# A change to a kernel

A Trainium2 kernel in raw Bass. Each change is traced through the code before it is run; then its result is given, and at the end why.

## The inputs

From the reference program:

~~~python
D_MODEL = 1024
BATCH = 1
SEQ = 1024
DEPTH = 1
ATTN_HEADS = 8
KV_HEADS = 2
HEAD_DIM = 64
ATTN_WIDTH = ATTN_HEADS * HEAD_DIM
KV_WIDTH = KV_HEADS * HEAD_DIM
CONV_CHANNELS = D_MODEL - ATTN_WIDTH
MIX_WIDTH = ATTN_WIDTH + CONV_CHANNELS
IN_WIDTH = ATTN_WIDTH + 2 * KV_WIDTH + 2 * CONV_CHANNELS
CONV_KERNEL = 31
WINDOW = 128
BLOCK = 128
ROPE_THETA = 10000.0
PEER_HEADS = 8
N_KEYS = 128
N_EXPERTS = N_KEYS * N_KEYS
PEER_QDIM = 256
PEER_TOPK = 16
PEER_BLOCK = 128
EPS = 1e-6
NEG = -1e30
kernel_name = "hymba_conformer_swa_peer_block"
_drawn_inputs = setup_inputs
def setup_inputs(seed: int = 0) -> dict:
    key = jax.random.key(seed)
    ks = jax.random.split(key, 20)
    f32 = jnp.float32
    L = DEPTH
    def gain(k, n):
        return (1.0 + 0.02 * jax.random.normal(k, (L, n), f32))
    return {
        "x": jax.random.normal(ks[0], (BATCH, SEQ, D_MODEL), f32),
        "norm_mix_g": gain(ks[1], D_MODEL),
        "w_in": jax.random.normal(ks[2], (L, D_MODEL, IN_WIDTH), f32) * D_MODEL ** -0.5,
        "conv_w": jax.random.normal(ks[3], (L, CONV_KERNEL, CONV_CHANNELS), f32) * CONV_KERNEL ** -0.5,
        "conv_b": 0.02 * jax.random.normal(ks[4], (L, CONV_CHANNELS), f32),
        "conv_ln_g": gain(ks[5], CONV_CHANNELS),
        "conv_ln_b": 0.02 * jax.random.normal(ks[6], (L, CONV_CHANNELS), f32),
        "attn_sinks": 0.5 * jax.random.normal(ks[7], (L, ATTN_HEADS), f32),
        "attn_out_g": gain(ks[8], ATTN_WIDTH),
        "conv_out_g": gain(ks[9], CONV_CHANNELS),
        "w_out": jax.random.normal(ks[10], (L, MIX_WIDTH, D_MODEL), f32) * (0.5 * MIX_WIDTH ** -0.5),
        "norm_ffn_g": gain(ks[11], D_MODEL),
        "peer_w_q": jax.random.normal(ks[12], (L, D_MODEL, PEER_HEADS * PEER_QDIM), f32) * D_MODEL ** -0.5,
        "peer_sub_keys": jax.random.normal(ks[13], (L, PEER_HEADS, 2, N_KEYS, PEER_QDIM // 2), f32) * (PEER_QDIM // 2) ** -0.5,
        "peer_u": jax.random.normal(ks[14], (L, N_EXPERTS, D_MODEL), f32) * D_MODEL ** -0.5,
        "peer_v": jax.random.normal(ks[15], (L, N_EXPERTS, D_MODEL), f32) * 0.5,
        "final_norm_g": (1.0 + 0.02 * jax.random.normal(ks[16], (D_MODEL,), f32)),
    }
def setup_inputs(seed=0):
    import zlib
    import numpy as np
    out = dict(_drawn_inputs(seed))
    spreads = {}
    factors = {'conv_ln_b': 2.792,
     'attn_sinks': 8.0,
     'attn_out_g': 2.986,
     'conv_out_g': 2.864,
     'final_norm_g': 2.86}
    for name, (base, spread) in spreads.items():
        noise = np.random.default_rng([zlib.crc32(name.encode()), seed]).standard_normal(out[name].shape)
        drawn = base * np.exp(spread * noise) if base else spread * noise
        out[name] = __import__('jax').numpy.asarray(drawn.astype(out[name].dtype))
    for name, factor in factors.items():
        out[name] = (out[name] * factor).astype(out[name].dtype)
    return out
~~~

## The kernel

This version passes the check below. Parts that the changes do not touch are left out, as marked.

~~~python
from contextlib import ExitStack
import concourse.bass as bass
from concourse import mybir
P = 128
D = 1024
T = 1024
DK = D // P
NT = T // P
HEADS, KVH, HD = 8, 2, 64
GQ = HEADS // KVH
CONV = 512
CC = CONV // P
# ... lines 13 to 15 left out
NKEY = 128
# ... lines 17 to 20 left out
HALF = T // 2
HT = HALF // P
SUB = 32
HOT = 8
HQ = HOT // 4
BLOCKS = P // HOT
# ... lines 27 to 47 stand in the diff
CH_GATE = (0, 2, 10, 12)
# ... lines 49 to 57 left out
G_EPS = CW + CC * TAPS
G_PI = G_EPS + 1
G_END = G_PI + 1
# ... lines 61 to 63 left out
BF16 = mybir.dt.bfloat16
# ... lines 65 to 74 stand in the diff
    early = ExitStack()
    def sb(name, shape, dt=F32, where=ctx):
        return where.enter_context(nc.sbuf_tensor(name, shape, dt))
    def at(offset, name, shape, dt=F32):
        with ExitStack() as there:
            if offset:
                there.enter_context(nc.sbuf_tensor(f"below_{name}", [P, offset // 4], F32))
            return there.enter_context(nc.sbuf_tensor(name, shape, dt))
    def sem(name):
        return ctx.enter_context(nc.semaphore(name))
    with ctx:
        con = sb("con", [P, C_COS])
        par = sb("par", [P, G_END])
        small = sb("small", [P, 64])
        iota2 = sb("iota2", [P, NKEY, 2], BF16)
        acc = sb("acc", [P, NT, D], where=early)
# ... lines 91 to 110 left out
        HN, MID = 32768, 65536
# ... lines 112 to 117 left out
        xh = [at(MID + 40960, "xh0", [P, DK, HALF], F32R), at(MID + 90592, "xh1", [P, DK, HALF], F32R)]
        xl = [at(MID + 57344, "xl0", [P, DK, HALF], F32R), at(MID + 106976, "xl1", [P, DK, HALF], F32R)]
        i16p = at(MID + 74208, "i16p", [P, NT, HP, TOPK, 2], BF16)
# ... lines 121 to 127 stand in the diff
        hsel = at(MID + 2048, "hsel", [P, HT, P])
        selI = at(MID + 4096, "selI", [P, HT, BLOCKS, 2, HOT], BF16)
# ... lines 130 to 139 left out
        idsE = at(MID + 38912, "idsE", [P, HT, P], U32)
# ... lines 141 to 163 stand in the diff
            st = s16[:, i, :, :].rearrange("p (h s) k -> p h s k", s=2)
# ... lines 165 to 168 left out
        def flat(t):
            return t[:, :, :].rearrange("p n k -> p (n k)")
        def bank2(b):
            return ps[:, b:b + 2, :].rearrange("p b n -> p (b n)")
# ... lines 173 to 178 left out
        def sems(names):
            return [sem(n) for n in names.split()]
# ... lines 181 to 187 left out
        ao_root, ao_rec, ao_scaled, ao_t, ao_mixed, at_ready, at_added = sems(
            "ao_root ao_rec ao_scaled ao_t ao_mixed at_ready at_added")
        wo_ready, h_ready, h_root, h_rec, h_scaled, h_t, hnT_ready = sems(
            "wo_ready h_ready h_root h_rec h_scaled h_t hnT_ready")
# ... lines 192 to 202 stand in the diff
        hot_eq, hot_plain, hot_scaled, gp_ready, gp_free = sems("hot_eq hot_plain hot_scaled gp_ready gp_free")
        gates_out = [sem("gates_out0"), sem("gates_out1")]
        xh_ready, xl_ready = sem("xh_ready"), sem("xl_ready")
        u_in = [sem(f"u_in{k}") for k in range(2)]
# ... lines 207 to 209 left out
        hp_ready, gelu_ready, w_ready, wh_ready, wl_ready = sems("hp_ready gelu_ready w_ready wh_ready wl_ready")
        op_ready, op_free = sems("op_ready op_free")
        f_root, f_ready, fg_in = sems("f_root f_ready fg_in")
# ... lines 213 to 220 left out
        def _(sp):
# ... lines 222 to 235 left out
            sp.dma_start(acc[:, HT:NT, :], x[HALF:T, :].rearrange("(n p) d -> p n d", p=P)).then_inc(x_in[1], 16)
            def load_wq(m):
# ... lines 238 to 254 stand in the diff
                             gbuf[m % 2][:, :, :].rearrange("p (g c) t -> p g (c t)", c=GC)).then_inc(gates_out[m % 2], 16)
# ... lines 256 to 260 left out
            load_x(0)
            load_x(1)
            for m in range(3, HP):
# ... lines 264 to 285 stand in the diff
                for c in range(GC):
                    n = g * GC + c
                    if not first or c >= 2:
# ... lines 289 to 291 left out
                    if not first or c >= VR:
                        sp.wait_ge(vh_ready, n - VR + 1)
                        sp.wait_ge(vl_ready, n - VR + 1)
                    sp.dma_start(v_raw[:, c % VR, :], v_tab[g * GC + c]).then_inc(v_in[c], 16)
                    if c == (0 if first else 1):
# ... lines 297 to 309 stand in the diff
            sp.wait_ge(f_out, 16 * NT)
        @block.gpsimd
        def _(pool):
# ... lines 313 to 316 left out
            for c in (0, 2):
# ... lines 318 to 323 left out
                for k in range(1, TAPS):
# ... lines 325 to 327 left out
                    nc.gpsimd.tensor_tensor(y, y, tap[:, k % 2, :], ALU.add)
                pool.drain()
                pool.sem_inc(conv_pool, 1)
            for m in range(HP):
# ... lines 332 to 357 stand in the diff
                n, k = divmod(q, P)
# ... lines 359 to 379 stand in the diff
                act.wait_ge(xT_in[k], 16)
# ... lines 381 to 404 left out
            def copy_part(j):
                act.wait_ge(part_ready, j + 1)
                t0 = j % 2 * HALF
# ... lines 408 to 496 left out
            def copy_query(m, half):
                act.wait_ge(q_ready, 2 * m + half + 1)
                if m >= 2:
                    act.wait_ge(ks_ready, 2 * (m - 2) + half + 1)
                nc.scalar.copy(qc[:, m % 2, half * HALF:(half + 1) * HALF], ps[:, 2 * (m % 2) + half, :]).then_inc(q_copied, 1)
            for m in range(HP):
                for half in range(2):
# ... lines 504 to 530 stand in the diff
                i, b = divmod(n, BLOCKS)
                m = n * HOT // SUB
                if b * HOT % SUB == 0 and m >= 2:
                    act.wait_ge(gates_out[m % 2], m // 2 * 16)
                for e in range(HQ):
# ... lines 536 to 592 stand in the diff
                    act.wait_ge(v_in[c], 16 * (g + 1))
                    nc.scalar.copy(vh[:, c, :], v_raw[:, c % VR, :]).then_inc(vh_ready, 1)
                    act.wait_ge(hp_ready, n + 1)
                    if not first or c >= 2:
                        act.wait_ge(wl_ready, n - 1)
# ... lines 598 to 605 stand in the diff
                        split_u(g + 1, c - 2)
            def final_squares(n):
                nc.scalar.activation(fjunk[:, :], acc[:, n, :], ACT.Square, accum_out=small[:, n:n + 1])
                act.drain()
            def final_root(n0, n1):
                nc.scalar.activation(small[:, 8 + n0:8 + n1], small[:, n0:n1], ACT.Sqrt, bias=par[:, G_EPS:G_PI],
                                     scale=1.0 / D).then_inc(f_root, 1)
            group(0, first=True)
# ... lines 614 to 627 stand in the diff
                final_root(HT + t, HT + t + 1)
        @block.vector
        def _(dve):
# ... lines 631 to 789 left out
            def pick(p, step):
# ... lines 791 to 849 left out
                elif step == 10:
                    dve.wait_ge(exp_ready, p + 1)
                    nc.vector.tensor_reduce(den[:, 1, :], best[:, :, :], AX.X, ALU.add)
                    dve.drain()
# ... lines 854 to 861 stand in the diff
                elif step in (12, 13):
                    rows = picks[:, :, :, :, :, :].rearrange("p d h c a e -> p (d h c) (a e)")
                    for n in (TOPK, TOPK // 2) if step == 12 else (TOPK // 4, TOPK // 8):
# ... lines 865 to 867 left out
                    if step == 13:
                        last.then_inc(sel_ready, 1)
                        if i < HT:
                            dve.drain()
                            nc.vector.scalar_tensor_tensor(out=idf[:, :], in0=sel3[:, 0, :], scalar=float(NKEY),
# ... lines 873 to 879 stand in the diff
                nc.vector.tensor_tensor(lx[hb % 2][:, :, :], xraw[:, hb % 2, :, :], hx[hb % 2][:, :, :].bitcast(F32),
                                        ALU.subtract).then_inc(lx_ready, 1)
            def mark(i, b):
                n = i * BLOCKS + b
                if b == 0:
                    dve.wait_ge(selT_ready, i + 1)
# ... lines 886 to 909 stand in the diff
                dve.wait_ge(uh_ready, n + 1)
# ... lines 911 to 937 stand in the diff
                    nc.vector.tensor_tensor(vl[:, c, :], v_raw[:, c % VR, :], vh[:, c, :].bitcast(F32),
                                            ALU.subtract).then_inc(vl_ready, 1)
                    if c == 0:
                        dve.wait_ge(g_in, 16 * (g + 1))
                    dve.wait_ge(gelu_ready, m + 1)
# ... lines 943 to 976 stand in the diff
                dve.drain()
# ... lines 978 to 992 stand in the diff
# ... lines 993 to 1150 left out
            def key_scores(m):
                for half in range(2):
# ... lines 1153 to 1155 left out
                    for n in range(HT):
                        t0 = half * HALF + n * P
# ... lines 1158 to 1173 left out
            for m in range(HP):
                query(m)
                if m:
# ... lines 1177 to 1183 stand in the diff
                    pe.wait_ge(ks_free, HP)
                for d in range(3):
                    last = nc.tensor.transpose(ps[:, 4, d * P:(d + 1) * P], sel3[:, d, :], ident)
                last.then_inc(selT_ps, 1)
            def hot_block(n):
                b = n % BLOCKS
                pe.wait_ge(hot_plain, n + 1 + RAW)
                pe.wait_ge(hot_scaled, n + 1 + RAW)
# ... lines 1192 to 1225 stand in the diff
                    pe.wait_ge(ul_ready, n + 1)
                    pe.wait_ge(uh_ready, n + 1)
                    if not first or c >= 2:
# ... lines 1229 to 1246 left out
                pe.wait_ge(wl_ready, g * GC + GC)
                for k in range(2):
                    second(k, [GC - 1]).then_inc(op_ready, 1)
                for k in range(2, 8):
# ... lines 1251 to 1258 stand in the diff
_INS = ["x", "norm_mix_g", "w_in", "conv_w", "conv_b", "conv_ln_g", "conv_ln_b", "attn_sinks", "attn_out_g",
        "conv_out_g", "w_out", "norm_ffn_g", "peer_w_q", "peer_sub_keys", "peer_u", "peer_v", "final_norm_g"]
def constants():
# ... lines 1262 to 1266 left out
    half = HD // 2
    for m in range(P):
        first = m % HD < half
# ... lines 1270 to 1279 left out
def kernel(**inputs):
# ... lines 1281 to 1284 left out
    def rows(m):
        return m.reshape(m.shape[0] // P, P, -1).transpose(1, 0, 2)
# ... lines 1287 to 1297 left out
    uX = a["peer_u"][0].reshape(NB, WIDTH, DK, P).transpose(0, 3, 2, 1)
# ... lines 1299 to 1317 left out
~~~

## The check

Each version is built for the chip and then run in the instruction-level simulator with its race detector on. The run must end, and the outputs must be finite and agree with the reference within bounds. A version can fail by a data race, a semaphore race, a deadlock, NaN or inf, wrong values, a read of memory that it has not written, or a refusal by the build. The simulator fills memory that was never written with NaN and refuses most reads of bytes that still belong to an earlier tile. The race detector takes semaphore waits and drains, with what follows from them, as order. Queue order serves between TensorE's matmuls and transposes, except in the row-tile case below; on another engine it does not order a compute instruction's write after an earlier compute instruction's read, whatever the distance. It also counts as data races, when nothing orders them, two engines on one PSUM bank and 32-partition quadrant, reads included; two matmuls from different row tiles of one tiling mode into one bank and quadrant; and two Pool instructions in which different Q7 cores both read or both write the same 16 partitions, the cores being counted from each operand's start partition. A wait on an engine's compute instruction covers its earlier compute instructions. Most reads of SBUF or PSUM bytes last written under another tensor's name are refused, padding included.

## Change 1, to the kernel above

~~~diff
--- before.py
+++ after.py
@@ -27,21 +27,24 @@
 RAW = 4
 ROWS = 2
 ROWS_CREDIT = ROWS * HQ
-BANKS = 4
+BANKS = 2
 WIDE = 4
 NCAND = WIDE * TOPK + (TOPK - WIDE) * WIDE
 STEPS_PICK = 14
-PICK_STEPS = 4
-PICKED = list(range(NT // 2, NT)) + list(range(NT // 2))
-TURN_AT = [STEPS_PICK * (i + 1) // (2 * PICK_STEPS) for i in range(NT // 2)]
+PT = 2
+PICKED = [4, 0, 5, 6, 7, 1, 2, 3]
+TURNED = [p for p in range(NT) if PICKED[p] >= HT]
 GC = 4
 NG = NKEY // GC
 NB = NKEY // 4
 WIDTH = 4 * P
 KH = DK // 2
 PITCH = NKEY * P
-HOT_FROM = NB
-HOTS = 2
+HALVES = 2 * NB
+HOT_SPAN = 3
+EARLY_ROWS = 96
+EARLY_CHUNKS = 8
+ROWS_FROM = 12
 VS = 8
 VR = 2
 PER_GROUP = P // (NG // HT)
@@ -65,10 +68,17 @@
 ALU = mybir.AluOpType
 ACT = mybir.ActivationFunctionType
 AX = mybir.AxisListType
+def picks_done(hb):
+    return min(NT * STEPS_PICK, NT * STEPS_PICK * (hb + 1) // HALVES)
+def half_of_step(k):
+    return next(hb for hb in range(HALVES) if picks_done(hb) > k)
+def share(total, parts, n):
+    return total * n // parts
 def decoder_block(nc, x, xT, w_in, w_out, w_q, keysT, uT, uX, v_tab, consts, params, final_g, out):
     gates = nc.dram_tensor("gates", (NG, P, HALF // SUB, GC, SUB), F32, kind="Internal").ap()
-    hidden = nc.dram_tensor("hidden", (HALF, PITCH), F32, kind="Internal").ap()
-    hidden_items = hidden.rearrange("t (e o) -> (t e) o", o=1)
+    hidden = [nc.dram_tensor(f"hidden{p}", (PT * P, PITCH), F32, kind="Internal").ap() for p in range(HT // PT)]
+    hidden_items = [h.rearrange("t (e o) -> (t e) o", o=1) for h in hidden]
+    x_rows = nc.dram_tensor("x_rows", (2, P, DK, HALF), F32, kind="Internal").ap()
     h_rows = nc.dram_tensor("h_rows", (P, NT, D), F32, kind="Internal").ap()
     v_rows = v_tab.rearrange("a b d -> (a b) d")
     ctx = ExitStack()
@@ -121,7 +131,7 @@
         wqbuf = at(MID + 123360, "wqbuf", [P, 2, DK, P])
         wqh = at(MID + 131552, "wqh", [P, 2, DK, P], F32R)
         xraw = at(HN, "xraw", [P, 2, KH, WIDTH])
-        hst = at(HN + 16384, "hst", [P, HT, WIDTH])
+        hst = at(HN + 16384, "hst", [P, 2 * PT, WIDTH])
         hx = [at(HN + 24576, "hx0", [P, KH, WIDTH], F32R), at(MID + 8192, "hx1", [P, KH, WIDTH], F32R)]
         lx = [at(MID + 82400, "lx0", [P, KH, WIDTH], F32R), at(MID + 123360, "lx1", [P, KH, WIDTH], F32R)]
         gA = at(MID, "gA", [P, HT, P])
@@ -141,23 +151,22 @@
         picks = at(MID + 131552, "picks", [P, 2, PH, TOPK // 2, TOPK, 2], BF16)
         sel3 = at(MID + 139744, "sel3", [P, 3, P])
         idf = at(MID + 2048, "idf", [P, P])
-        gbuf = [at(MID + 16384, "gbuf0", [P, NKEY, SUB]), at(16384, "gbuf1", [P, NKEY, SUB])]
-        marks = [at(offset, f"marks{k}", [P, RAW // 2, 2, HOT // 2, NKEY, 2], BF16)
-                 for k, offset in enumerate((MID + 131552, MID + 74208))]
+        gbuf = [at(MID + 90592, "gbuf0", [P, NKEY, SUB]), at(16384, "gbuf1", [P, NKEY, SUB])]
+        marks = at(MID + 106976, "marks", [P, RAW, 2, HOT // 2, NKEY, 2], BF16)
         hot = at(0, "hot", [P, ROWS, 2, HOT, P])
-        vring = [at(offset, f"vring{k}", [P, D]) for k, offset in enumerate(
-            (HN + 8192, HN + 12288, HN + 16384, HN + 20480, MID + 16384, MID + 20480, MID + 127456, MID + 4096))]
+        vring = [at(MID + offset, f"vring{k}", [P, D]) for k, offset in enumerate(
+            (16384, 20480, 24576, 28672, 32768, 74208, 78304, 131552))]
         u_raw = at(HN, "u_raw", [P, 2, D])
         uh = at(HN + 24576, "uh", [P, 2, DK, P], F32R)
-        ul = at(MID + 131552, "ul", [P, 2, DK, P], F32R)
-        v_raw = at(MID + 8192, "v_raw", [P, VR, D])
-        wh = at(MID + 24576, "wh", [P, GC, HALF], F32R)
-        hg = at(MID + 32768, "hg", [P, 2, HALF])
+        ul = at(MID + 82400, "ul", [P, 2, DK, P], F32R)
+        v_raw = at(HN + 8192, "v_raw", [P, VR, D])
+        wh = at(MID + 8192, "wh", [P, GC, HALF], F32R)
+        hg = at(MID + 135648, "hg", [P, 2, HALF])
         vh = at(MID + 40960, "vh", [P, GC, D], F32R)
         vl = at(MID + 57344, "vl", [P, GC, D], F32R)
-        gt = at(MID + 74208, "gt", [P, HALF // SUB, GC, SUB])
-        wl = at(MID + 82400, "wl", [P, GC, HALF], F32R)
-        fg = at(MID + 123360, "fg", [P, D])
+        gt = at(HN + 16384, "gt", [P, HALF // SUB, GC, SUB])
+        wl = at(MID + 123360, "wl", [P, GC, HALF], F32R)
+        fg = at(MID + 90592, "fg", [P, D])
         fjunk = at(HN, "fjunk", [P, D])
         ps = ctx.enter_context(nc.psum_tensor("ps", [P, 8, 512], F32))
         def candidate_sums(i):
@@ -192,11 +201,12 @@
         q_ready, q_copied, ks_ready, ks_free, wqh_ready, wql_ready = sems("q_ready q_copied ks_ready ks_free wqh_ready wql_ready")
         xraw_in = [sem("xraw_in0"), sem("xraw_in1")]
         hx_ready, lx_ready, x_half, h1_ready, h1_free = sems("hx_ready lx_ready x_half h1_ready h1_free")
-        hst_out = [sem(f"hst_out{n}") for n in range(HT)]
+        hst_out = [sem(f"hst_out{n}") for n in range(2 * PT)]
         best_ready, exp_ready, sel_ready, selT_ps, selT_ready = sems("best_ready exp_ready sel_ready selT_ps selT_ready")
         ids_ready = sem("ids_ready")
-        el_in = sem("el_in")
+        el_in = [sem("el_in0"), sem("el_in1")]
         act_ready, wA_ready = sems("act_ready wA_ready")
+        x_out, x_back = sems("x_out x_back")
         rows_out, rows_in = sem("rows_out"), [sem("rows_in0"), sem("rows_in1")]
         v_got = [sem(f"v_got{k}") for k in range(VS)]
         cb_done, a_done = sems("cb_done a_done")
@@ -238,17 +248,20 @@
                 if m >= 2:
                     sp.wait_ge(wql_ready, m - 1)
                 sp.dma_start(wqbuf[:, m % 2, :, :], w_q[m]).then_inc(wq_in_slot[m % 2], 16)
-            def load_x(hb):
-                if hb >= 2:
-                    sp.wait_ge(lx_ready, hb - 1)
+            def load_x(H):
+                if H >= 2:
+                    sp.wait_ge(lx_ready, H - 1)
                 else:
                     sp.wait_ge(xl_ready, 2 * DK)
-                sp.dma_start(xraw[:, hb % 2, :, :],
-                             uX[hb // 2, :, hb % 2 * KH:(hb % 2 + 1) * KH, :]).then_inc(xraw_in[hb % 2], 16)
-            def store_hidden(b):
-                for n in range(HT):
-                    sp.wait_ge(h1_free, b * HT + n + 1)
-                    sp.dma_start(hidden[n * P:(n + 1) * P, b * WIDTH:(b + 1) * WIDTH], hst[:, n, :]).then_inc(hst_out[n], 16)
+                hb = H % HALVES
+                sp.dma_start(xraw[:, H % 2, :, :],
+                             uX[hb // 2, :, hb % 2 * KH:(hb % 2 + 1) * KH, :]).then_inc(xraw_in[H % 2], 16)
+            def store_hidden(B):
+                b = B % NB
+                for n in range(PT):
+                    sp.wait_ge(h1_free, B * PT + n + 1)
+                    sp.dma_start(hidden[B // NB][n * P:(n + 1) * P, b * WIDTH:(b + 1) * WIDTH],
+                                 hst[:, B % 2 * PT + n, :]).then_inc(hst_out[B % 2 * PT + n], 16)
             def write_gates(m):
                 sp.wait_ge(gp_free, (m + 1) * (SUB // 4) + BANKS)
                 sp.dma_start(gates[:, :, m, :, :].rearrange("g p c t -> p g (c t)"),
@@ -264,22 +277,30 @@
                 load_wq(m)
             sp.wait_ge(h_scaled, NT)
             sp.dma_start(h_rows[:, :, :], acc[:, :, :]).then_inc(rows_out, 16)
-            for b in range(NB):
-                for hb in (2 * b + 2, 2 * b + 3):
-                    if hb < 2 * NB:
-                        load_x(hb)
-                store_hidden(b)
-                if 2 * b >= HOT_FROM:
-                    write_gates(b - HOT_FROM // 2)
-            sp.wait_ge(lx_ready, 2 * NB)
+            for B in range(2 * NB):
+                for H in (2 * B + 2, 2 * B + 3):
+                    if H < 2 * HALVES:
+                        load_x(H)
+                if B == 1:
+                    sp.dma_start(x_rows[0], xh[1][:, :, :].bitcast(F32)).then_inc(x_out, 16)
+                    sp.dma_start(x_rows[1], xl[1][:, :, :].bitcast(F32)).then_inc(x_out, 16)
+                store_hidden(B)
+                for m in range(HALF // SUB):
+                    if NB + (HOT_SPAN * SUB // HOT * (m + 1) - 1) // DK + 1 == B:
+                        write_gates(m)
+                if B == NB + HOT_SPAN * HT * BLOCKS // DK + 1:
+                    for b in range(2):
+                        sp.wait_ge(gates_out[b], 16 * (HALF // SUB // 2))
+                    sp.wait_ge(gp_ready, HT * BLOCKS * HQ + ROWS_CREDIT)
+                    for half in (1, 0):
+                        sp.dma_start(acc[:, half * HT:(half + 1) * HT, :],
+                                     h_rows[:, half * HT:(half + 1) * HT, :]).then_inc(rows_in[half], 16)
+                    sp.wait_ge(hot_scaled, HT * BLOCKS + RAW)
+                    sp.dma_start(xh[1][:, :, :].bitcast(F32), x_rows[0]).then_inc(x_back, 16)
+                    sp.dma_start(xl[1][:, :, :].bitcast(F32), x_rows[1]).then_inc(x_back, 16)
             for c in range(2):
+                sp.wait_ge(lx_ready, 2 * HALVES)
                 sp.dma_start(u_raw[:, c, :], uT[c]).then_inc(u_in[c], 16)
-            for b in range(2):
-                sp.wait_ge(gates_out[b], 16 * (HALF // SUB // 2))
-            sp.wait_ge(gp_ready, HT * BLOCKS * HQ + ROWS_CREDIT)
-            def load_rows(half):
-                sp.dma_start(acc[:, half * HT:(half + 1) * HT, :],
-                             h_rows[:, half * HT:(half + 1) * HT, :]).then_inc(rows_in[half], 16)
             def load_gates(g):
                 sp.dma_start(gt[:, :, :, :], gates[g]).then_inc(g_in, 16)
             def load_group(g, first=False):
@@ -297,13 +318,13 @@
                         if not first:
                             sp.wait_ge(w_ready, g * GC)
                         load_gates(g)
-            sp.wait_ge(h1_ready, NB * HT)
+            for n in range(2 * PT):
+                sp.wait_ge(hst_out[n], 16 * NB)
             load_group(0, first=True)
-            load_rows(1)
-            load_rows(0)
-            sp.dma_start(fg[:, :], final_g.partition_broadcast(P)).then_inc(fg_in, 16)
             for g in range(1, NG):
                 load_group(g)
+            sp.wait_ge(hp_ready, NKEY)
+            sp.dma_start(fg[:, :], final_g.partition_broadcast(P)).then_inc(fg_in, 16)
             for n in range(NT):
                 sp.wait_ge(f_ready, n + 1)
                 sp.dma_start(out[n * P:(n + 1) * P, :], acc[:, n, :]).then_inc(f_out, 16)
@@ -332,26 +353,26 @@
                 pool.wait_ge(wqh_ready, m + 1)
                 nc.gpsimd.tensor_tensor(wql[:, m % 2, :, :], wqbuf[:, m % 2, :, :], wqh[:, m % 2, :, :].bitcast(F32),
                                         ALU.subtract).then_inc(wql_ready, 1)
-            pool.sem_inc(hot_scaled, RAW)
-            for n in range(HT * BLOCKS):
+            def scale_hot(n):
                 i, b = divmod(n, BLOCKS)
                 pool.wait_ge(hot_eq, n + 1)
                 pool.wait_ge(gp_ready, (n + 1) * HQ)
                 gate = selG[:, i, b * HOT:(b + 1) * HOT].rearrange("p (c e) -> p c e", e=2)
                 nc.gpsimd.tensor_tensor(hot[:, b % ROWS, 1, :, :].rearrange("p (c e) k -> p c e k", e=2),
-                                        marks[b % RAW // 2][:, b % 2, 1, :, :, :].rearrange("p c k e -> p c e k"),
+                                        marks[:, b % RAW, 1, :, :, :].rearrange("p c k e -> p c e k"),
                                         gate.unsqueeze(3).to_broadcast([P, HOT // 2, 2, NKEY]),
                                         ALU.mult).then_inc(hot_scaled, 1)
-            def gather_value(c, j):
-                if c and j == 0:
-                    pool.wait_ge(act_ready, c)
-                n, k = divmod(c * PER_GROUP + j, P)
+            def gather_value(q):
+                c, j = divmod(q, PER_GROUP)
+                if c >= 2 and j == 0:
+                    pool.wait_ge(act_ready, c - 1)
+                n, k = divmod(q, P)
+                if q % (PT * P) == 0:
+                    for slot in range(2 * PT):
+                        pool.wait_ge(hst_out[slot], 16 * (NB // 2) * (n // PT + 1))
                 nc.gpsimd.indirect_dma_start(
-                    out=hsel[:, n, k:k + 1], out_offset=None, in_=hidden_items,
-                    in_offset=bass.IndirectOffsetOnAxis(ap=idsE[:, n, k:k + 1], axis=0)).then_inc(el_in, 16)
-            def gather_values(c):
-                for j in range(PER_GROUP):
-                    gather_value(c, j)
+                    out=hsel[:, n, k:k + 1], out_offset=None, in_=hidden_items[n // PT],
+                    in_offset=bass.IndirectOffsetOnAxis(ap=idsE[:, n, k:k + 1], axis=0)).then_inc(el_in[c % 2], 16)
             def gather_row(q):
                 if q >= VS:
                     pool.wait_ge(cb_done, q - VS + 1)
@@ -359,21 +380,37 @@
                 nc.gpsimd.indirect_dma_start(
                     out=vring[q % VS][:, :], out_offset=None, in_=v_rows,
                     in_offset=bass.IndirectOffsetOnAxis(ap=idsA[:, n, k:k + 1], axis=0)).then_inc(v_got[q % VS], 16)
+            pool.sem_inc(hot_scaled, RAW)
             pool.wait_ge(ids_ready, HT)
-            for n in range(HT):
-                pool.wait_ge(hst_out[n], 16 * NB)
-            gather_values(0)
-            gather_values(1)
-            pool.wait_ge(lx_ready, 2 * NB)
-            pool.wait_ge(hot_scaled, HT * BLOCKS + RAW)
-            for b in range(2):
-                pool.wait_ge(gates_out[b], 16 * (HALF // SUB // 2))
-            for c in range(NG):
-                for j in range(PER_GROUP + VS):
-                    if j < PER_GROUP:
-                        gather_row(c * PER_GROUP + j)
-                    if j >= VS and c + 2 < NG:
-                        gather_value(c + 2, j - VS)
+            pool.wait_ge(sel_ready, NT)
+            early_values = EARLY_CHUNKS * PER_GROUP
+            values = rows = 0
+            for hb in range(HALVES):
+                for n in range(HT * BLOCKS):
+                    if (HOT_SPAN * n + 2) // KH == hb:
+                        scale_hot(n)
+                todo = values + (4 if hb < 8 else 2)
+                while values < min(todo, early_values):
+                    gather_value(values)
+                    values += 1
+                todo = 0
+                if hb >= ROWS_FROM:
+                    todo = VS + share(EARLY_ROWS, HALVES - ROWS_FROM, hb - ROWS_FROM + 1)
+                elif hb >= ROWS_FROM - VS // 2:
+                    todo = rows + 2
+                while rows < min(todo, EARLY_ROWS):
+                    gather_row(rows)
+                    rows += 1
+            for g in range(NG):
+                rows_end = EARLY_ROWS + share(HT * P - EARLY_ROWS, NG - 1, min(g + 1, NG - 1))
+                values_end = min(HT * P, early_values + (g + 1) * PER_GROUP)
+                while rows < rows_end or values < values_end:
+                    if rows < rows_end:
+                        gather_row(rows)
+                        rows += 1
+                    if values < values_end:
+                        gather_value(values)
+                        values += 1
         @block.scalar
         def _(act):
             for k in range(DK):
@@ -504,27 +541,27 @@
                     copy_query(m, half)
                 if m + 2 < HP:
                     split_wq(m + 2)
-            def high_u(hb):
-                b = hb // 2
-                act.wait_ge(xraw_in[hb % 2], 16 * (b + 1))
-                if hb == 1:
+            def high_u(H):
+                B = H // 2
+                act.wait_ge(xraw_in[H % 2], 16 * (B + 1))
+                if H == 1:
                     act.wait_ge(ks_ready, 2 * HP)
-                elif hb >= 2 and hb % 2:
-                    act.wait_ge(h1_ready, b * HT)
-                elif hb >= 2:
-                    act.wait_ge(x_half, b)
-                nc.scalar.copy(hx[hb % 2][:, :, :], xraw[:, hb % 2, :, :]).then_inc(hx_ready, 1)
-            def evict(b, n):
-                act.wait_ge(h1_ready, b * HT + n + 1)
-                if b:
-                    act.wait_ge(hst_out[n], 16 * b)
-                nc.scalar.copy(hst[:, n, :], ps[:, n, :]).then_inc(h1_free, 1)
+                elif H >= 2 and H % 2:
+                    act.wait_ge(h1_ready, B * PT)
+                elif H >= 2:
+                    act.wait_ge(x_half, B)
+                nc.scalar.copy(hx[H % 2][:, :, :], xraw[:, H % 2, :, :]).then_inc(hx_ready, 1)
+            def evict(B, n):
+                act.wait_ge(h1_ready, B * PT + n + 1)
+                if B >= 2:
+                    act.wait_ge(hst_out[B % 2 * PT + n], 16 * (B // 2))
+                nc.scalar.copy(hst[:, B % 2 * PT + n, :], ps[:, B % 2 * PT + n, :]).then_inc(h1_free, 1)
             def exps(i):
                 act.wait_ge(best_ready, i + 1)
                 nc.scalar.activation(best[:, :, :], best[:, :, :], ACT.Exp).then_inc(exp_ready, 1)
             def selected(i):
                 act.wait_ge(selT_ps, i + 1)
-                if True:
+                if i < HT:
                     nc.scalar.copy(selI[:, i, :, :, :], ps[:, 4, 0:2 * P].rearrange("p (d b t) -> p b d t", d=2, b=BLOCKS))
                     nc.scalar.copy(selG[:, i, :], ps[:, 4, 2 * P:3 * P]).then_inc(selT_ready, 1)
             def gather(n):
@@ -536,57 +573,64 @@
                     t0 = b * HOT % SUB + e * 4
                     act.wait_ge(gp_ready, n * HQ + e + 1 + ROWS_CREDIT)
                     nc.scalar.copy(gbuf[m % 2][:, :, t0:t0 + 4].rearrange("p i t -> p t i"),
-                                   ps[:, 4 + 2 * (n % 2) + e, :].rearrange("p (t i) -> p t i", t=4)).then_inc(gp_free, 1)
+                                   ps[:, 4 + e, :].rearrange("p (t i) -> p t i", t=4)).then_inc(gp_free, 1)
             def plain(i, b):
                 n = i * BLOCKS + b
                 act.wait_ge(hot_eq, n + 1)
                 act.wait_ge(gp_ready, (n + 1) * HQ)
                 nc.scalar.copy(hot[:, b % ROWS, 0, :, :].rearrange("p (c e) k -> p c e k", e=2),
-                               marks[b % RAW // 2][:, b % 2, 0, :, :, :].rearrange("p c k e -> p c e k")).then_inc(hot_plain, 1)
-            def split_half(hb):
-                if hb < 2 * NB:
-                    high_u(hb)
+                               marks[:, b % RAW, 0, :, :, :].rearrange("p c k e -> p c e k")).then_inc(hot_plain, 1)
+            def split_half(H):
+                if H < 2 * HALVES:
+                    high_u(H)
                     for p in range(NT):
-                        if (p * STEPS_PICK + 6) // PICK_STEPS == hb - 1:
+                        if half_of_step(p * STEPS_PICK + 6) == H - 1:
                             exps(p)
-            def hot_copies(n):
-                if n >= 0:
-                    gather(n)
-                if n + HOTS < HT * BLOCKS:
-                    plain(*divmod(n + HOTS, BLOCKS))
+            def gelu_values(c):
+                act.wait_ge(el_in[c % 2], 16 * PER_GROUP * (c // 2 + 1))
+                hs = flat(hsel)[:, c * PER_GROUP:(c + 1) * PER_GROUP]
+                nc.scalar.activation(hs, hs, ACT.Gelu).then_inc(act_ready, 1)
             split_half(0)
             split_half(1)
-            for h in range(2 * NB):
-                if h == HOT_FROM - 1:
+            for H in range(HALVES):
+                if H % 2:
+                    for n in range(PT):
+                        evict(H // 2, n)
+                if H == HALVES - 1:
                     act.sem_inc(gp_free, BANKS)
                     act.sem_inc(hot_plain, RAW)
                     act.wait_ge(rows_out, 16)
-                n = (h - HOT_FROM) * HOTS
-                if h >= HOT_FROM - 1:
-                    hot_copies(n)
-                if h % 2:
-                    for t in range(HT):
-                        evict(h // 2, t)
-                split_half(h + 2)
-                if h >= HOT_FROM - 1:
-                    hot_copies(n + 1)
-                if h % 2:
-                    for i in range(HT):
-                        if TURN_AT[i] == h // 2:
-                            selected(i)
-            def gelu_values(c):
-                act.wait_ge(el_in, 16 * PER_GROUP * (c + 1))
-                hs = hsel[:, :, :].rearrange("p n k -> p (n k)")[:, bass.ds(c * PER_GROUP, PER_GROUP)]
-                nc.scalar.activation(hs, hs, ACT.Gelu).then_inc(act_ready, 1)
+                split_half(H + 2)
+                for i in range(HT):
+                    if half_of_step((TURNED[i] + 1) * STEPS_PICK - 1) == H:
+                        selected(i)
+            for n in range(ROWS):
+                plain(*divmod(n, BLOCKS))
+            for hb in range(HALVES):
+                H = HALVES + hb
+                for kk in range(KH):
+                    n, r = divmod(hb * KH + kk, HOT_SPAN)
+                    if r == HOT_SPAN - 1 and n < HT * BLOCKS:
+                        gather(n)
+                        if n + ROWS < HT * BLOCKS:
+                            plain(*divmod(n + ROWS, BLOCKS))
+                if H % 2:
+                    for n in range(PT):
+                        evict(H // 2, n)
+                split_half(H + 2)
+                for c in range(EARLY_CHUNKS):
+                    if (6 + 4 * c if c < 2 else 2 + 8 * c) == hb:
+                        gelu_values(c)
             def split_u(g, c):
                 act.wait_ge(u_in[c % 2], 16 * (g * (GC // 2) + c // 2 + 1))
                 nc.scalar.copy(uh[:, c % 2, :, :].rearrange("p k e -> p (k e)"), u_raw[:, c % 2, :]).then_inc(uh_ready, 1)
-            act.wait_ge(h1_ready, NB * HT)
+            act.wait_ge(x_half, 2 * NB)
             split_u(0, 0)
             split_u(0, 1)
-            gelu_values(0)
             def group(g, first=False, last=False):
-                if not first:
+                if first:
+                    act.wait_ge(h1_ready, 2 * NB * PT)
+                else:
                     act.wait_ge(op_ready, g * 8)
                 for c in range(GC):
                     n = g * GC + c
@@ -598,8 +642,8 @@
                     nc.scalar.activation(hg[:, c % 2, :], ps[:, c % 2, :], ACT.Gelu).then_inc(gelu_ready, 1)
                     act.wait_ge(w_ready, n + 1)
                     nc.scalar.copy(wh[:, c, :], hg[:, c % 2, :]).then_inc(wh_ready, 1)
-                    if c == 1 and not last:
-                        gelu_values(g + 1)
+                    if c == 1 and g and EARLY_CHUNKS + g - 1 < NG:
+                        gelu_values(EARLY_CHUNKS + g - 1)
                     if c < 2:
                         split_u(g, c + 2)
                     elif not last:
@@ -614,14 +658,11 @@
             for g in range(1, NG - 1):
                 group(g)
             group(NG - 1, last=True)
-            act.wait_ge(a_done, HT - 1)
+            act.wait_ge(a_done, HT)
             act.wait_ge(ul_ready, NKEY)
-            for n in range(HT - 1):
+            for n in range(HT):
                 final_squares(n)
-            final_root(0, HT - 1)
-            act.wait_ge(a_done, HT)
-            final_squares(HT - 1)
-            final_root(HT - 1, HT)
+            final_root(0, HT)
             for t in range(HT):
                 act.wait_ge(op_free, (NG - 1) * 8 + HT + t + 1)
                 final_squares(HT + t)
@@ -854,8 +895,8 @@
                     nc.vector.reciprocal(den[:, 0, :], den[:, 1, :])
                 elif step == 11:
                     dve.drain()
-                    if 0 < p <= HT:
-                        dve.wait_ge(selT_ps, p)
+                    if any(t < p for t in TURNED):
+                        dve.wait_ge(selT_ps, sum(t < p for t in TURNED))
                     gate = gA[:, i, :] if i < HT else sel3[:, 2, :]
                     nc.vector.tensor_tensor(gate.rearrange("p (h k) -> p h k", h=PH), best[:, :, :],
                                             den[:, 0, :].unsqueeze(2).to_broadcast([P, PH, TOPK]), ALU.mult)
@@ -873,7 +914,7 @@
                                                            in1=sel3[:, 1, :], op0=ALU.mult, op1=ALU.add)
                             dve.drain()
                             nc.vector.tensor_copy(idsA[:, i, :], idf[:, :])
-                            nc.vector.tensor_scalar(idsE[:, i, :], idf[:, :], par[:, G_PI:G_PI + 1], float(i * P * PITCH),
+                            nc.vector.tensor_scalar(idsE[:, i, :], idf[:, :], par[:, G_PI:G_PI + 1], float(i % PT * P * PITCH),
                                                     ALU.add, ALU.add).then_inc(ids_ready, 1)
             def low_wide(hb):
                 dve.wait_ge(hx_ready, hb + 1)
@@ -886,24 +927,13 @@
                 dve.wait_ge(hot_plain, n + 1)
                 dve.wait_ge(hot_scaled, n + 1)
                 nc.vector.tensor_tensor(
-                    marks[b % RAW // 2][:, b % 2, :, :, :, :].rearrange("p d c k e -> p (d c) k e"),
+                    marks[:, b % RAW, :, :, :, :].rearrange("p d c k e -> p (d c) k e"),
                     selI[:, i, b, :, :].rearrange("p d (c e) -> p (d c) e", e=2).unsqueeze(2)
                     .to_broadcast([P, HOT, NKEY, 2]),
                     iota2[:, :, :].unsqueeze(1).to_broadcast([P, HOT, NKEY, 2]), ALU.is_equal).then_inc(hot_eq, 1)
-            for hb in range(2 * NB):
-                low_wide(hb)
-                for k in range(PICK_STEPS * hb, PICK_STEPS * (hb + 1)):
-                    if k < NT * STEPS_PICK:
-                        pick(*divmod(k, STEPS_PICK))
-                if hb >= HOT_FROM:
-                    if hb == HOT_FROM:
-                        dve.drain()
-                    for n in range((hb - HOT_FROM) * HOTS, (hb - HOT_FROM + 1) * HOTS):
-                        mark(*divmod(n, BLOCKS))
-            dve.wait_ge(h1_ready, NB * HT)
             def weights(c):
                 dve.wait_ge(act_ready, c + 1)
-                cs = bass.ds(c * PER_GROUP, PER_GROUP)
+                cs = slice(c * PER_GROUP, (c + 1) * PER_GROUP)
                 nc.vector.tensor_tensor(flat(hsel)[:, cs], flat(hsel)[:, cs], flat(gA)[:, cs], ALU.mult).then_inc(wA_ready, 1)
             def low_u(g, c):
                 n = g * GC + c
@@ -911,27 +941,54 @@
                 nc.vector.tensor_tensor(ul[:, c % 2, :, :].rearrange("p k e -> p (k e)"), u_raw[:, c % 2, :],
                                         uh[:, c % 2, :, :].rearrange("p k e -> p (k e)").bitcast(F32),
                                         ALU.subtract).then_inc(ul_ready, 1)
+            def finish(n):
+                dve.wait_ge(cb_done, (n + 1) * P)
+                nc.vector.tensor_tensor(acc[:, n, :], acc[:, n, :], bank2(6), ALU.add).then_inc(a_done, 1)
+            def combine(q):
+                n, k = divmod(q, P)
+                if q % PER_GROUP == 0:
+                    weights(q // PER_GROUP)
+                    dve.wait_ge(wA_ready, q // PER_GROUP + 1)
+                dve.wait_ge(v_got[q % VS], 16 * (q // VS + 1))
+                w = hsel[:, n, k:k + 1]
+                if k == 0:
+                    if n:
+                        dve.wait_ge(a_done, n)
+                    nc.vector.tensor_scalar(bank2(6), vring[q % VS][:, :], w, None, ALU.mult).then_inc(cb_done, 1)
+                else:
+                    dve.wait_ge(cb_done, q)
+                    nc.vector.scalar_tensor_tensor(out=bank2(6), in0=vring[q % VS][:, :], scalar=w, in1=bank2(6),
+                                                   op0=ALU.mult, op1=ALU.add).then_inc(cb_done, 1)
+                if k == P - 1:
+                    finish(n)
+            for H in range(HALVES):
+                low_wide(H)
+                for k in range(picks_done(H - 1) if H else 0, picks_done(H)):
+                    pick(*divmod(k, STEPS_PICK))
+            dve.drain()
+            dve.wait_ge(x_out, 32)
+            marked = 0
+            for hb in range(HALVES):
+                low_wide(HALVES + hb)
+                while marked < min(HT * BLOCKS, KH * (hb + 1) // HOT_SPAN + 1):
+                    mark(*divmod(marked, BLOCKS))
+                    marked += 1
+                if hb >= ROWS_FROM:
+                    for q in range(share(EARLY_ROWS, HALVES - ROWS_FROM, hb - ROWS_FROM),
+                                   share(EARLY_ROWS, HALVES - ROWS_FROM, hb - ROWS_FROM + 1)):
+                        combine(q)
+            dve.wait_ge(x_half, 2 * NB)
             low_u(0, 0)
             low_u(0, 1)
-            weights(0)
-            def combine(n, e, j, fresh=False):
-                g = e + n * (NG // HT)
-                dve.wait_ge(v_got[j % VS], 16 * (g * (PER_GROUP // VS) + j // VS + 1))
-                w = hsel[:, n, bass.ds(e * PER_GROUP + j, 1)]
-                if j == 0:
-                    dve.wait_ge(wA_ready, g + 1)
-                if fresh:
-                    if n:
-                        dve.wait_ge(a_done, n)
-                    nc.vector.tensor_scalar(bank2(6), vring[j % VS][:, :], w, None, ALU.mult).then_inc(cb_done, 1)
-                else:
-                    dve.wait_ge(cb_done, g * PER_GROUP + j)
-                    nc.vector.scalar_tensor_tensor(out=bank2(6), in0=vring[j % VS][:, :], scalar=w, in1=bank2(6),
-                                                   op0=ALU.mult, op1=ALU.add).then_inc(cb_done, 1)
-            def group(n, e, first=False, last=False):
-                g = e + n * (NG // HT)
-                fresh = isinstance(e, int) and e == 0
-                js = iter(range(PER_GROUP))
+            dve.wait_ge(h1_ready, 2 * NB * PT)
+            for half in range(2):
+                dve.wait_ge(rows_in[half], 16)
+            def group(g, last=False):
+                start, end = (EARLY_ROWS + share(HT * P - EARLY_ROWS, NG - 1, min(n, NG - 1)) for n in (g, g + 1))
+                steps = [share(end - start, GC + 8, n) for n in range(GC + 9)]
+                def rows(step):
+                    for q in range(start + steps[step], start + steps[step + 1]):
+                        combine(q)
                 for c in range(GC):
                     m = g * GC + c
                     dve.wait_ge(vh_ready, m + 1)
@@ -943,34 +1000,22 @@
                     nc.vector.tensor_tensor(hg[:, c % 2, :].rearrange("p (s t) -> p s t", t=SUB),
                                             hg[:, c % 2, :].rearrange("p (s t) -> p s t", t=SUB),
                                             gt[:, :, c, :], ALU.mult).then_inc(w_ready, 1)
-                    combine(n, e, next(js), fresh and c == 0)
+                    rows(c)
                     dve.wait_ge(wh_ready, m + 1)
                     nc.vector.tensor_tensor(wl[:, c, :], hg[:, c % 2, :], wh[:, c, :].bitcast(F32),
                                             ALU.subtract).then_inc(wl_ready, 1)
-                    if c == 3 and not last:
-                        weights(g + 1)
                     if c < 2:
                         low_u(g, c + 2)
                     elif not last:
                         low_u(g + 1, c - 2)
                 for k in range(8):
-                    if k < 4 if last else k % 2 == 0:
-                        combine(n, e, next(js))
-                    if last and k < 4:
-                        combine(n, e, next(js))
                     dve.wait_ge(op_ready, g * 8 + k + 1)
                     dst = acc[:, HT + k % HT, (k // HT) * 512:(k // HT + 1) * 512]
                     nc.vector.tensor_tensor(dst, dst, ps[:, 2 + k % 4, :], ALU.add).then_inc(op_free, 1)
-                    if k < 4 if last else True:
-                        combine(n, e, next(js))
-                    if last and k == 3:
-                        finish(n)
+                    rows(GC + k)
                     if last and k == 5:
                         dve.wait_ge(fg_in, 16)
-                        final_tiles(0, HT - 1, 1)
-            def finish(n):
-                dve.wait_ge(cb_done, (n + 1) * P)
-                nc.vector.tensor_tensor(acc[:, n, :], acc[:, n, :], bank2(6), ALU.add).then_inc(a_done, 1)
+                        final_tiles(0, HT, 1)
             def final_tiles(n0, n1, roots):
                 dve.wait_ge(f_root, roots)
                 nc.vector.reciprocal(small[:, 16 + n0:16 + n1], small[:, 8 + n0:8 + n1])
@@ -978,15 +1023,10 @@
                 for n in range(n0, n1):
                     nc.vector.scalar_tensor_tensor(out=acc[:, n, :], in0=acc[:, n, :], scalar=small[:, 16 + n:17 + n],
                                                    in1=fg[:, :], op0=ALU.mult, op1=ALU.mult).then_inc(f_ready, 1)
-            for n in range(HT):
-                group(n, 0, first=n == 0)
-                for e in range(1, NG // HT - (n == HT - 1)):
-                    group(n, e)
-                if n < HT - 1:
-                    finish(n)
-            group(HT - 1, NG // HT - 1, last=True)
-            for n in range(HT - 1, NT):
-                final_tiles(n, n + 1, n - HT + 3)
+            for g in range(NG):
+                group(g, last=g == NG - 1)
+            for n in range(HT, NT):
+                final_tiles(n, n + 1, n - HT + 2)
         @block.tensor
         def _(pe):
             mm = nc.tensor.matmul
@@ -1177,7 +1217,7 @@
                     key_scores(m - 1)
             key_scores(HP - 1)
             def turn_selected(i):
-                pe.wait_ge(sel_ready, i + 1)
+                pe.wait_ge(sel_ready, TURNED[i] + 1)
                 if i:
                     pe.wait_ge(selT_ready, i)
                 else:
@@ -1192,34 +1232,36 @@
                 for e in range(HQ):
                     pe.wait_ge(gp_free, n * HQ + e + 1)
                     for q in range(4):
-                        last = mm(ps[:, 4 + 2 * (n % 2) + e, q * P:(q + 1) * P], hot[:, b % ROWS, 1, e * 4 + q, :],
+                        last = mm(ps[:, 4 + e, q * P:(q + 1) * P], hot[:, b % ROWS, 1, e * 4 + q, :],
                                   hot[:, b % ROWS, 0, e * 4 + q, :], start=True, stop=True)
                     last.then_inc(gp_ready, 1)
-            def hidden_half(hb):
-                b = hb // 2
-                pe.wait_ge(lx_ready, hb + 1)
+            def hidden_half(H):
+                B = H // 2
+                pe.wait_ge(lx_ready, H + 1)
                 for kk in range(KH):
-                    k = hb % 2 * KH + kk
-                    for n in range(HT):
-                        if k == 0 and b:
-                            pe.wait_ge(h1_free, (b - 1) * HT + n + 1)
+                    k = H % 2 * KH + kk
+                    for n in range(PT):
+                        t0 = (H // HALVES * PT + n) * P
+                        if k == 0 and B >= 2:
+                            pe.wait_ge(h1_free, (B - 2) * PT + n + 1)
                         for w, u in ((xh[0], hx), (xh[0], lx), (xl[0], hx)):
-                            last = mm(ps[:, n, :], w[:, k, n * P:(n + 1) * P], u[hb % 2][:, kk, :],
+                            last = mm(ps[:, B % 2 * PT + n, :], w[:, k, t0:t0 + P], u[H % 2][:, kk, :],
                                       start=k == 0 and w is xh[0] and u is hx, stop=k == DK - 1 and w is xl[0])
                         if k == DK - 1:
                             last.then_inc(h1_ready, 1)
                     if k == KH - 1:
                         last.then_inc(x_half, 1)
-                    if hb >= HOT_FROM and kk % 2:
-                        hot_block((hb - HOT_FROM) * HOTS + kk // 2)
-            for hb in range(2 * NB):
-                if hb == HOT_FROM:
-                    pe.sem_inc(gp_ready, ROWS_CREDIT)
-                hidden_half(hb)
-                if hb % 2:
-                    for i in range(HT):
-                        if TURN_AT[i] == hb // 2:
-                            turn_selected(i)
+                    hot, r = divmod((H - HALVES) * KH + kk, HOT_SPAN)
+                    if 0 <= hot < HT * BLOCKS and r == HOT_SPAN - 1:
+                        hot_block(hot)
+            for H in range(HALVES):
+                hidden_half(H)
+                for i in range(HT):
+                    if half_of_step((TURNED[i] + 1) * STEPS_PICK - 1) == H:
+                        turn_selected(i)
+            pe.sem_inc(gp_ready, ROWS_CREDIT)
+            for H in range(HALVES, 2 * HALVES):
+                hidden_half(H)
             def group(g, first=False):
                 for c in range(GC):
                     n = g * GC + c
@@ -1251,8 +1293,9 @@
                     if not first or k >= 4:
                         pe.wait_ge(op_free, g * 8 + k - 3)
                     second(k, range(GC)).then_inc(op_ready, 1)
-            pe.wait_ge(h1_free, NB * HT)
+            pe.wait_ge(h1_free, 2 * NB * PT)
             pe.wait_ge(gp_free, HT * BLOCKS * HQ + BANKS)
+            pe.wait_ge(x_back, 32)
             group(0, first=True)
             for g in range(1, NG):
                 group(g)
~~~

### Trace

1. Hunks in order.
 - Constants: BANKS 2, PT=2, PICKED=[4,0,5,6,7,1,2,3], TURNED=[0,2,3,4], HALVES=64, HOT_SPAN=3.
 - DRAM: `hidden` becomes two tensors of 256 rows, and `x_rows` is new.
 - SBUF: gbuf0, marks, vring, ul, v_raw, wh, hg, gt, wl and fg move.
 - Semaphores: hst_out[4], el_in[2], x_out, x_back.
 - SP: two passes over the experts, xh1/xl1 spilled and reloaded, fg loaded late.
 - Pool: `scale_hot`, value gathers and row gathers interleave.
 - Act: evict order, `plain`/`gather` pacing, early gelus.
 - DVE: pick spread, early `combine`, per-group row shares.
 - PE: banks `B % 2 * PT + n` for hidden and `4 + e` for hot.

2. Space. gbuf0 is 128\*32\*4=16384 B at MID+90592, exactly xh1. marks is 4\*2\*4\*128\*2\*2=16384 B at MID+106976, exactly xl1. ul covers lx0, wl covers lx1 (123360..131552), wh covers hx1. vring7 is 131552..135648 and hg 135648..139744, where sel3 begins. v_raw covers the upper half of xraw, gt covers hst. Live tensors abut without crossing.

3. Are xh1/xl1 saved before being overwritten? SP stores them at B=1. DVE does `dve.wait_ge(x_out, 32)` before any mark. gbuf0 is written by `gather`, behind gp_ready, which follows hot_plain and so hot_eq. During both passes PE reads only xh[0]/xl[0], with t0=(H//64\*2+n)\*128, giving 0..511. The overwrite is ordered.

4. Reload at B=32+3\*64//8+1=57. hot_block n sits at index 3n+2, so n=63 is at 191, which is B=55. write_gates(15) is at 32+191//8+1=56, waiting gp_free 16\*8+2=130; the supply is 2+128. SP then waits gates_out 128 each, gp_ready 132 and hot_scaled 68. These cover PE's hot reads, the gate DMAs and marks' readers. The x_rows read follows x_out through the mark chain. PE waits `x_back, 32` before group 0. Nothing at B=55 or 56 needs SP beyond B=57.

5. Hidden matmul. Banks 0..3 alternate by B; k=0 waits h1_free (B-2)\*2+n+1, which is the evict of that bank. Act waits hst_out 16\*(B//2) for its slot. hx0 reuse waits x_half B (H-2 finished), hx1 waits h1_ready 2B. Both free the matching lx, since low_wide waits hx_ready. Totals: x_half 64, h1_ready 128, hst_out 32\*16 per slot. All later waits use these figures.

6. Picks: 112 steps over 64 halves, 1.75 each. Turn 0 comes after step 13, H=7; turn 1 after step 41, H=23; turns 2 and 3 at H=31 and 39. sel3 is overwritten from step 11 on: p=1 waits selT_ps 1, p=2 also 1, p=3 waits 2, p=4 waits 3, later ones 4. p=3 step 11 is step 53, H=30, after the turn at 23. TURNED gives tiles 4..7 in order, matching selI index i.

7. Does the new pick order clobber anything? Tile 0 now writes idsA, idsE, gA and idf at p=1, while scores of 5, 6, 7 are still needed. idsE is at MID+38912; the addresses of s16 and idsA are in left-out lines. If s16 ended at MID+40960 its tiles 4..7 would be hit. The printed lines neither show nor exclude it; the risk stays.

8. Hot ring. gp_free credit 2: hot_block(n), e needs 2n+e+1, which is the gather of bank 4+e for n-1. plain(n) waits gp_ready 2(n+1)=4+2(n-1), hence block n-2 done. Pacing: at hb=0, act's plain(2) needs mark 2, in DVE's hb=1; that needs hx_ready 66, split before hb 0. Generally act at hb needs (4hb+10)//3 marks and DVE through hb+1 gives (4hb+11)//3. It never starves.

9. Is hot's write after the h_rows store of acc? Act waits rows_out before `plain`, and pool's scale_hot(0) is reached through mark 0, whose hot_plain wait the four credits can satisfy before act's rows_out wait. The Trainium skill says DMAs from one queue do not complete in order. This chain is the one the earlier code used: credits, then rows_out. DVE lines 631 to 789 are left out, so a further rows_out wait cannot be checked. A possible but unestablished gap.

10. Early values. Pool gathers 4 per half for 8 halves, then 2: 32 by hb 7, 128 by hb 55. gelus run at hb 6, 10, 18, 26, ..., 58, after each chunk is complete (3, 7, 15, ..., 55). Chunk c waits act_ready c-1, so el_in[c%2] never gains increments from chunk c+2 before gelu c. q=0 waits 256 on all four hst_out slots, pass one complete; q=256 waits 512. Pass two stores to the other DRAM tensor. idsE uses i % PT, staying below 2^22, exact in fp32.

11. Early rows. Rows 0..7 are issued at hb 8..11; row 8 at hb 12 waits cb_done 1, which DVE supplies at hb 12 after its marks. DVE's chunk 5 comes at hb 55 and gelu 5 at hb 42. Ring reuse waits cb_done q-7. Row 95 is below 127, so `finish` never touches acc before rows_in. Picks storage under vring is finished: pool waited sel_ready 8 and ids_ready 4.

12. Group phase. Rows go 96, 109, 122, ..., 512 at group 31, which has none. Group 2 reaches row 128, chunk 8: gelu 8 is in act's group 1, its gathers in pool's g=0. Gelus stop at g=24 with chunk 31. These dependencies point to an earlier group or earlier within the group. uh and ul begin after x_half 64 (H=126 is the last reader of hx0/lx0); vh, vl, wh, wl after h1_ready 128.

13. Tail. fg waits hp_ready 128, after xh1's last read. final_root(0,4) gives f_root 1; final_tiles(4) wants 2, and its op_free 253 is posted by k=4 before DVE's wait at k=5. PE's local name `hot` in hidden_half does not hide the tensor inside hot_block. No cycle appears.

14. Weighing: no certain fault stands. The riskiest new access is marks over xl1, closed by `dve.wait_ge(x_out, 32)`. What remains is the unseen placement under the pick order of step 7 and the rows_out edge of step 9. A pass is expected.

Verdict before the run: it passes the check (chance of passing: 69 in 100).

### Result

The version passed the check. It also gave the right result on a Trainium2 chip.

## Why change 1 passed

A near version deadlocked:

~~~text
DeadlockException: Deadlock detected!
simulate(): machine quiescent with 8 timeline(s) still parked — deadlock:
  Core 0: PL waits for DVE, DVE waits for ACT, ACT waits for PE, PE waits for PL.
  The program has branches, so an instruction said to be still to come may never run.
  Core 0: PL is stuck at I-2406 (RegisterMove, just before kernel.py:381): cb_done (Sem203) is 49 and must be >= 50. DVE I-11148 (TensorScalarPtr, kernel.py:957) would add 1, but comes 4 instructions after I-11142, where DVE is stuck; 462 more instructions would add to it.
[cut]
~~~

From that version to this one (the hunks that bear on the fault; 4 others are left out):

~~~diff
--- before.py
+++ after.py
@@ -395,5 +394,9 @@
                     gather_value(values)
                     values += 1
-                todo = rows + (2 if hb >= 8 else 0)
+                todo = 0
+                if hb >= ROWS_FROM:
+                    todo = VS + share(EARLY_ROWS, HALVES - ROWS_FROM, hb - ROWS_FROM + 1)
+                elif hb >= ROWS_FROM - VS // 2:
+                    todo = rows + 2
                 while rows < min(todo, EARLY_ROWS):
                     gather_row(rows)
~~~

The easiest place to break is Pool's in-order stream, which mixes `gather_row(rows)` with the `scale_hot(n)` calls that PE needs. Row q waits `cb_done` at q - 7, and only DVE's `combine` raises it.

The line that keeps it right is `todo = VS + share(EARLY_ROWS, HALVES - ROWS_FROM, hb - ROWS_FROM + 1)`. The last row Pool issues in a half then waits for exactly the share of combines that DVE finishes in the same half. DVE's half depends on Act two halves earlier, and so only on earlier Pool work.

The near version issued two rows per half from hb 8, while DVE combines 96 rows over 52 halves, about 1.85 per half. The lead grew. At hb 36 Pool issues rows 56 and 57, and row 57 needs `cb_done` 50. DVE has done 49 after hb 38, and the fiftieth comes in hb 39.

There `low_wide(103)` needs `hx_ready` 104, which Act gives only after `gather(49)`. PE's `hot_block(49)` needs `scale_hot(49)`, which stands in Pool's hb 37. That is the message's cycle PL, DVE, ACT, PE; its 462 further increments are 512 - 50. The message names only Pool's semaphore, so the other three waits are likely. The rule, an in-order stream waiting on something behind itself, comes from the code and the message.

The trace in hindsight. The forecast was right. Step 11 decided it for the row ring: row 8 at hb 12 waits `cb_done` 1, which DVE supplies in hb 12. It ran only that first trip and never compared the two rates, which is where the near version failed; the equality at every later half was left unstated. Step 8 closed the hot ring's pacing with a correct general count.

The pass settles the doubts of steps 7 and 9 for this program: neither the placement of s16 and idsA nor the `rows_out` edge failed. The doubt of step 7 rested on left-out lines, and the lines that settle it are still unseen.

To carry over. When one in-order engine both fills a ring and feeds the chain that drains it, compare cumulative issue and drain counts at a middle and a late trip; agreement on the first reuse is not enough.
